# A change to a kernel

A Trainium2 kernel in Tile. Each change is traced through the code before it is run; then its result is given, and at the end why.

## The inputs

From the reference program:

~~~python
D_MODEL = 2048
BATCH = 1
SEQ = 512
DEPTH = 1
HEAD_DIM = 64
N_HEADS_SWA = 16
N_KV_SWA = 4
N_HEADS_FOX = 16
WINDOW = 128
BLOCK = 128
SWA_WIDTH = N_HEADS_SWA * HEAD_DIM
KV_WIDTH = N_KV_SWA * HEAD_DIM
FOX_WIDTH = N_HEADS_FOX * HEAD_DIM
MIX_WIDTH = SWA_WIDTH + FOX_WIDTH
IN_COLS = SWA_WIDTH + 2 * KV_WIDTH + 3 * FOX_WIDTH + N_HEADS_FOX
N_GROUPS = 4
EXPERTS_PER_GROUP = 8
N_EXPERTS = N_GROUPS * EXPERTS_PER_GROUP
TOP_K = 2
D_EXPERT = 512
MOE_BLOCK = 128
EPS = 1e-6
kernel_name = "hymba_swa_sink_fox_hier_moe_adaln"
_drawn_inputs = setup_inputs
def setup_inputs(seed: int = 0) -> dict:
    key = jax.random.key(seed)
    ks = jax.random.split(key, 20)
    f32 = jnp.float32
    L, D = DEPTH, D_MODEL
    def nrm(k, shape, s):
        return s * jax.random.normal(k, shape, f32)
    return {
        "x": nrm(ks[0], (BATCH, SEQ, D), 1.0),
        "c": nrm(ks[1], (BATCH, D), 1.0),
        "w_ada": nrm(ks[2], (L, D, 6 * D), 0.5 * D ** -0.5),
        "b_ada": nrm(ks[3], (L, 6 * D), 0.01),
        "norm_mix_g": 1.0 + nrm(ks[4], (L, D), 0.05),
        "w_in": nrm(ks[5], (L, D, IN_COLS), D ** -0.5),
        "b_forget": 4.0 + nrm(ks[6], (L, N_HEADS_FOX), 0.5),
        "sinks": nrm(ks[7], (L, N_HEADS_SWA), 1.0),
        "out_norm_swa_g": 1.0 + nrm(ks[8], (L, SWA_WIDTH), 0.05),
        "out_norm_fox_g": 1.0 + nrm(ks[9], (L, FOX_WIDTH), 0.05),
        "w_out": nrm(ks[10], (L, MIX_WIDTH, D), MIX_WIDTH ** -0.5),
        "norm_moe_g": 1.0 + nrm(ks[11], (L, D), 0.05),
        "w_group": nrm(ks[12], (L, D, N_GROUPS), D ** -0.5),
        "b_group": nrm(ks[13], (L, N_GROUPS), 0.01),
        "w_expert": nrm(ks[14], (L, D, N_EXPERTS), D ** -0.5),
        "b_expert": nrm(ks[15], (L, N_EXPERTS), 0.01),
        "w_gate": nrm(ks[16], (L, N_EXPERTS, D, D_EXPERT), D ** -0.5),
        "w_up": nrm(ks[17], (L, N_EXPERTS, D, D_EXPERT), D ** -0.5),
        "w_down": nrm(ks[18], (L, N_EXPERTS, D_EXPERT, D), D_EXPERT ** -0.5),
        "final_g": 1.0 + nrm(ks[19], (D,), 0.05),
    }
def setup_inputs(seed=0):
    import zlib
    import numpy as np
    out = dict(_drawn_inputs(seed))
    spreads = {}
    factors = {'b_ada': 3.551,
     'norm_mix_g': 2.959,
     'sinks': 13.091,
     'out_norm_swa_g': 4.308,
     'out_norm_fox_g': 4.455,
     'norm_moe_g': 2.947,
     'b_group': 8.0,
     'b_expert': 8.0}
    for name, (base, spread) in spreads.items():
        noise = np.random.default_rng([zlib.crc32(name.encode()), seed]).standard_normal(out[name].shape)
        drawn = base * np.exp(spread * noise) if base else spread * noise
        out[name] = __import__('jax').numpy.asarray(drawn.astype(out[name].dtype))
    for name, factor in factors.items():
        out[name] = (out[name] * factor).astype(out[name].dtype)
    return out
~~~

## The kernel

This version passes the check below. Parts that the changes do not touch are left out, as marked.

~~~python
from contextlib import ExitStack
from itertools import chain
import concourse.bass as bass
import concourse.tile as tile
from concourse import mybir
from concourse._compat import with_exitstack
F32 = mybir.dt.float32
F32R = mybir.dt.float32r
BF = mybir.dt.bfloat16
I32 = mybir.dt.int32
AF = mybir.ActivationFunctionType
OP = mybir.AluOpType
AX = mybir.AxisListType
T = 512
D = 2048
TB = 4
# ... lines 17 to 48 left out
):
    nc = tc.nc
    PSUM = bass.MemoryType.PSUM
    V, S, G, PE, SP = nc.vector, nc.scalar, nc.gpsimd, nc.tensor, nc.sync
# ... lines 53 to 65 left out
    big = ctx.enter_context(tc.tile_pool(name="big", bufs=1))
# ... lines 67 to 69 left out
    sb = att.enter_context(tc.tile_pool(name="start", bufs=1))
# ... lines 71 to 77 left out
    ident = big.tile([128, 128], F32, name="ident")
    G.memset(ident, 1.0)
    G.affine_select(ident, ident, pattern=[[-1, 128]], compare_op=OP.is_equal, fill=0.0, base=0,
# ... lines 81 to 90 left out
    V.tensor_scalar(csig, csig, 1.0, None, op0=OP.add)
# ... lines 92 to 105 left out
        V.scalar_tensor_tensor(dst, tmp, 1.5, dst, op0=OP.add, op1=OP.mult)
# ... lines 107 to 167 left out
    def mm3(o, lhi, llo, rhi, rlo, first, last, **kw):
        PE.matmul(o, lhi, rhi, start=first, stop=False, **kw)
        PE.matmul(o, lhi, rlo, start=False, stop=False, **kw)
        PE.matmul(o, llo, rhi, start=False, stop=last, **kw)
    hT_hi = fr.tile([128, 4, 4, T], F32R, tag="B", name="hT_hi")
    hT_lo = [big.tile([128, 4 * n, T], F32R, tag=f"C{i}", name=f"hT_lo{i}") for i, n in enumerate((3, 1))]
    def kt(ts, k, sl=slice(0, T)):
        return ts[k // 12][:, k % 12, sl]
    def proj_T(accs, hi, lo, cc, j, jj, o=0):
        for i, a in enumerate(accs):
            sl = slice(o + i * 128, o + (i + 1) * 128)
            mm3(a, hi[:, jj, sl], lo[:, jj, sl], hT_hi[:, cc, j, :], kt(hT_lo, 4 * cc + j),
                cc == 0 and j == 0, cc == 3 and j == 3)
    xt = [big.tile([128, D], F32, tag=f"A{tb}", name=f"xt{tb}") for tb in range(TB)]
    xT = [sb.tile([128, 4, T], F32, name=f"xT{i}") for i in range(4)]
    rsb = fr.tile([128, T], F32, tag="gacc1", name="rsb", bufs=1)
# ... lines 184 to 198 left out
    def columns():
        vt = ps.tile([128, 2, 24], F32, tag="tr", name="vt")
        for j in range(2):
            PE.transpose(vt[:, j, :], vrow[:, 128 * j:128 * j + 128], ident[:24, :24])
        V.tensor_copy(vecs.rearrange("p n (u j) -> p n u j", j=2), vt.rearrange("p j (n u) -> p n u j", n=3))
        gps = ps.tile([128, 16], F32, tag="tr", name="gps")
        PE.transpose(gps, grow, ident[:16, :16])
        V.tensor_copy(gout, gps)
    def begin():
        for tb in range(TB):
            SP.dma_start(xt[tb], x[tb * 128:(tb + 1) * 128, :])
        scr = fr.tile([128, 2, 1024], F32, tag="ga", name="sqscr")
        for tb in range(TB):
# ... lines 212 to 216 left out
            for i in range(4):
                tr = ps.tile([128, 4, 128], F32, tag=f"acc{(4 * tb + i) % 6}", name=f"xTp_{tb}_{i}")
                for j in range(4):
                    k = 4 * i + j
                    PE.transpose(tr[:, j, :], xt[tb][:, k * 128:(k + 1) * 128], ident)
                o = xT[i][:, :, tb * 128:(tb + 1) * 128]
# ... lines 223 to 226 left out
        V.tensor_reduce(ssx, sx2, axis=AX.X, op=OP.add)
        V.tensor_scalar(ssx, ssx, 1.0 / D, EPS, op0=OP.mult, op1=OP.add)
        rsqrt_(rsx, ssx, tsx)
    def norm_row():
        rb = ps.tile([128, T], F32, tag="tr", name="rb")
        for tb in range(TB):
            PE.matmul(rb[:, tb * 128:(tb + 1) * 128], rsx[:, tb:tb + 1].to_broadcast([128, 128]), ident,
# ... lines 234 to 243 left out
    def gemv(u0, u1):
        n = 256 * (u1 - u0)
        ks = slice(2 * u0, 2 * u1)
        per = 512 // n
        for sec, dst in ((0, shA), (1, scA)):
            gv = ps.tile([128, 512], F32, tag="gv", name=f"gv_{sec}_{u0}")[:, :n]
            cols = slice(sec * D + u0 * 256, sec * D + u1 * 256)
# ... lines 251 to 276 left out
    def make_h(u0, u1):
        for k in range(2 * u0, 2 * u1 + 1):
            if k < 2 * u1:
                v = xT[k // 4][:, k % 4, :]
                V.scalar_tensor_tensor(v, v, scA[:, k:k + 1], rsb, op0=OP.mult, op1=OP.mult)
                S.activation(hT_hi[:, k // 4, k % 4, :], v, AF.Identity, bias=shA[:, k:k + 1])
            if k > 2 * u0:
                i, j = divmod(k - 1, 4)
                V.scalar_tensor_tensor(kt(hT_lo, k - 1), xT[i][:, j, :], shA[:, k - 1:k], hT_hi[:, i, j, :].bitcast(F32),
# ... lines 286 to 306 left out
    for what in FILLS:
        for kind, i, *to in what:
            if kind == "q":
                items += cols_items(((512 + 128 * i, 128), (768 + 128 * i, 128)), True)
            elif kind == "h":
# ... lines 312 to 338 left out
        for cc in range(4):
# ... lines 340 to 357 left out
        for _ in prev:
# ... lines 359 to 367 left out
    sb = att.enter_context(tc.tile_pool(name="att", bufs=1, reuse_waits="tile"))
    tri = sb.tile([128, 128], F32, tag="k0", name="tri")
    G.memset(tri, 1.0)
    G.affine_select(tri, tri, pattern=[[1, 128]], compare_op=OP.is_ge, fill=0.0, base=0, channel_multiplier=-1)
    causal_b = sb.tile([128, 128], BF, name="causal_b")
    G.memset(causal_b, 0.0)
    G.affine_select(causal_b, causal_b, pattern=[[-1, 128]], compare_op=OP.is_ge, fill=-BIG, base=0,
                    channel_multiplier=1)
    dist = sb.tile([128, 256], BF, name="dist")
    G.iota(dist, pattern=[[-1, 256]], base=128, channel_multiplier=1, allow_small_or_imprecise_dtypes=True)
    G.affine_select(dist, dist, pattern=[[-1, 256]], compare_op=OP.is_ge, fill=BIG, base=128,
                    channel_multiplier=1)
    G.affine_select(dist, dist, pattern=[[1, 256]], compare_op=OP.is_ge, fill=BIG, base=-1,
                    channel_multiplier=-1)
    ident_b = sb.tile([128, 128], BF, name="ident_b")
    V.tensor_copy(ident_b, ident)
    HALVES = [(e, slice(64 * e, 64 * e + 64), slice(64 - 64 * e, 128 - 64 * e)) for e in range(2)]
# ... lines 385 to 397 left out
    kTa = fr.tile([128, 2, 2, T], F32R, tag="ga", name="kTa")
    kTl = [sb.tile([128, 2, T], F32R, tag=t, name=f"kTl_{t}") for t in ("q1", "l1")]
    qTa = {}
    def q_chunks(g, i):
        qTa[g, i] = big.tile([128, 2, 2, T], F32R, tag=f"A{2 + i}", name=f"qTa_{g}_{i}")
# ... lines 403 to 405 left out
    for _ in prev:
# ... lines 407 to 417 left out
    def bank(shape, name):
        return pb["pool"].tile(shape, F32, tag=pb["tag"], name=name, bufs=pb["bufs"])
    oT = [big.tile([128, 4, T], F32, tag=f"A{i}", name=f"oT{i}") for i in range(2)]
# ... lines 421 to 424 left out
    def transposed(name, evacs):
        banks = accs("acc", name)
        for q in range(8):
# ... lines 428 to 432 left out
            else:
                for i, evac in enumerate(evacs):
                    for j in range(2):
                        sl = slice(i * 128, (i + 1) * 128)
                        mm3(banks[i], hi[:, j, sl], lo[:, j, sl], hT_hi[:, 3, 2 + j, :], kt(hT_lo, 14 + j),
# ... lines 438 to 440 left out
    def natural(w, banks, evac):
        per = 512 // w
        views = []
        def mm(q, hi, lo, tb, j):
            cc, k = q // 2, 2 * (q % 2) + j
            sl = slice(tb * 128, (tb + 1) * 128)
            mm3(views[tb], hT_hi[:, cc, k, sl], kt(hT_lo, 4 * cc + k, sl), hi[:, j], lo[:, j],
# ... lines 448 to 469 left out
    def ada_side(seq, pool, btag, bn):
        def finish(sec, g, acc):
            if sec in (3, 4):
                cp = bank([128, 4], f"cm_{sec}_{g}")
# ... lines 474 to 481 left out
            else:
                sl = slice(g * 512, (g + 1) * 512)
                p = bank([128, 512], f"gr_{sec}_{g}")
# ... lines 485 to 488 left out
                held.append(lambda: S.activation(o[:, sl], p, AF.Copy))
                if not hold[0]:
                    held.pop()()
        for sec, g in seq:
# ... lines 493 to 498 left out
            for n in range(8):
                if n < 7:
                    ts.append(ada_load(sec, g, (n + 1) // 2, 2 * ((n + 1) % 2)))
                for j in range(2):
                    s = csil[:, n // 2, 2 * (n % 2) + j:2 * (n % 2) + j + 1]
                    E, a = ((V, acc), (G, acc1))[j]
                    if n == 0:
                        E.tensor_scalar(a, ts[n][:, j, :], s, None, op0=OP.mult)
                    elif j == 0:
                        V.scalar_tensor_tensor(a, ts[n][:, j, :], s, a, op0=OP.mult, op1=OP.add)
                    else:
                        S.activation(ts[n][:, j, :], ts[n][:, j, :], AF.Copy, scale=s)
                        G.tensor_add(a, a, ts[n][:, j, :])
                    yield
            G.tensor_add(acc, acc, acc1)
            if sec in (2, 5):
                (G if sec == 5 else V).tensor_add(acc[0:1, :], acc[0:1, :], brow)
# ... lines 516 to 522 left out
    cumT = fr.tile([128, T], F32R, tag="gacc1", name="cumT", bufs=1)
    pick = sb.tile([128, 16], F32R, name="pick")
    V.tensor_add(pick, ident[:, 0:16], ident[:, 32:48])
# ... lines 526 to 531 left out
        V.tensor_tensor(az, az, zf, op=OP.max)
        S.activation(az, az, AF.Exp, scale=-1.0)
        S.activation(az, az, AF.Ln, bias=1.0)
        V.tensor_scalar(zf, zf, 0.0, None, op0=OP.min)
        V.tensor_sub(zf, zf, az)
    def cumulate():
        cps = bank([128, TB, 16], "cps")
        for tb in range(TB):
# ... lines 540 to 542 left out
    def cumulated(fill):
# ... lines 544 to 548 left out
        t = bank([128, TB, 128], "cumT")
        for tb in range(TB):
            PE.transpose(t[:, tb, :], cum[:, tb, :], ident)
# ... lines 552 to 554 left out
    def finish_o(o, r, chunk, kind):
        v = oT[chunk // 4][:, chunk % 4, :]
        S.activation(v, o, AF.Copy)
        rb = bank([128, T], f"rb_{chunk}")
        for n in range(TB):
            for e in range(2):
                PE.matmul(rb[64 * e:64 * e + 64, n * 128:(n + 1) * 128], r[:, e, n:n + 1].to_broadcast([128, 64]), ident,
                          start=n == 0, stop=n == TB - 1)
        V.tensor_mul(v, v, rb)
        sq = sb.tile([128, T], F32, tag="P", name=f"sq_{chunk}", bufs=PB)
        last = chunk == 15
        if last:
            S.activation(sq, v, AF.Square)
        else:
            G.tensor_mul(sq, v, v)
        if kind not in ssq:
            ssq[kind] = sb.tile([128, T], F32, tag="ssq", name=f"ssq_{kind}", bufs=1)
            G.tensor_copy(ssq[kind], sq)
        else:
            (V if last else G).tensor_add(ssq[kind], ssq[kind], sq)
    class Unit:
        pass
    def swa_units(pairs):
        for p in pairs:
            o = pb["pool"].tile([128, T], F32, tag="o", name=f"oa_{p}")
            bias = {}
            nm = sb.tile([128, 4, 2, 4], F32, tag="nm", name=f"nma_{p}", bufs=2)
            for half in range(2):
                pts = []
                for e in range(2):
# ... lines 585 to 587 left out
                    def a1(u=u, h=h, half=half, e=e, g=g, hf=hf, bias=bias, nm=nm):
# ... lines 589 to 592 left out
                        s = bank([128, 2, 256], f"sa_{h}_{half}")
                        u.P = sb.tile([128, 2, 256], F32, tag="P", name=f"pa_{h}_{half}", bufs=PB)
                        u.w = [256 if 2 * half + b else 128 for b in range(2)]
                        for b in range(2):
                            n, w = 2 * half + b, u.w[b]
                            k0 = (n - 1) * 128 if n else 0
                            sl = slice(n * 128, (n + 1) * 128)
                            PE.matmul(s[:, b, :w], q[:, sl], k[:, k0:k0 + w], start=True, stop=False)
                            PE.matmul(s[:, b, :w], q[:, sl], kl[:, k0:k0 + w], start=False, stop=True)
# ... lines 602 to 610 left out
                    def a2(last=half and e, nm=nm):
                        if last:
                            V.tensor_add(nm[:, 1], nm[:, 1], nm[:, 2])
                            V.reciprocal(nm[:, 3], nm[:, 1])
                    def b_(u=u, h=h, half=half, pts=pts):
                        pt = sb.tile([128, 4, 128], F32, tag="PT", name=f"pta_{h}_{half}", bufs=PTB)
                        tp = bank([128, 4, 128], f"ta_{h}_{half}")
                        nb = 0
                        for b in range(2):
                            for kb in range(u.w[b] // 128):
                                PE.transpose(tp[:, nb, :], u.P[:, b, kb * 128:(kb + 1) * 128], ident)
# ... lines 622 to 624 left out
                    def c_(p=p, half=half, o=o, pts=pts, nm=nm):
                        plan = (((0, slice(0, 2), 0, 256), (1, slice(2, 3), 128, 128)) if half == 0 else
                                ((2, slice(1, 3), 256, 256), (1, slice(0, 1), 256, 128), (3, slice(3, 4), 384, 128)))
# ... lines 628 to 636 left out
    def fox_units(pairs, qk, vbs):
        for p in pairs:
            o = pb["pool"].tile([128, T], F32, tag="o", name=f"ob_{p}")
            bias = {}
            nm = sb.tile([128, 4, 2, 4], F32, tag="nm", name=f"nmb_{p}", bufs=2)
            for half in range(2):
                pts = {}
                for e in range(2):
                    for b in range(2):
                        u = Unit()
                        h = 2 * p + e
                        def pre(h=h, e=e, bias=bias):
                            bp = bank([128, T], f"bp_{h}")
                            PE.matmul(bp, pick[:, h:h + 1].to_broadcast([128, 128]), cumT, start=True, stop=True)
                            bias[e] = sb.tile([128, T], F32, tag="bias", name=f"bb_{h}", bufs=2)
                            S.activation(bias[e], bp, AF.Copy)
                        def a1(u=u, h=h, e=e, p=p, n=2 * half + b, bias=bias, nm=nm):
                            q, k, kl = qk[p]
                            sl = slice(n * 128, (n + 1) * 128)
                            w = u.w = (n + 1) * 128
                            s = bank([128, T], f"sb_{h}_{n}")
                            PE.matmul(s[:, :w], q[:, e, sl], k[:, e, :w], start=True, stop=False)
                            PE.matmul(s[:, :w], q[:, e, sl], kl[:, e, :w], start=False, stop=False)
# ... lines 660 to 665 left out
                        def a2(last=half and e and b, nm=nm):
                            if last:
                                V.reciprocal(nm[:, 3], nm[:, 1])
                        def b_(u=u, h=h, e=e, half=half, b=b, pts=pts):
# ... lines 670 to 672 left out
                            tp = bank([128, 4, 128], f"tb_{h}_{n}")
                            for kb in range(n + 1):
                                PE.transpose(tp[:, kb, :], u.P[:, kb * 128:(kb + 1) * 128], ident)
# ... lines 676 to 701 left out
        late, at = None, -1
# ... lines 703 to 739 left out
    def heads2(i):
        q, k, kl = qks[i] = [sb.tile(s, F32R, tag=f"{t}{i % 2}", name=f"{t}_{i}")
                             for t, s in (("q", [128, 2, T]), ("k", [128, 2, T]), ("l", [128, 2, T]))]
# ... lines 743 to 758 left out
    def norm_o(kind):
        sp = bank([128, TB], f"sp_{kind}")
        for tb in range(TB):
# ... lines 762 to 773 left out
    def row_of(kind):
        rp = bank([128, TB, 128], f"rp_{kind}")
        for tb in range(TB):
            PE.transpose(rp[:, tb, :], rs_o[kind][:, tb:tb + 1].to_broadcast([128, 128]), ident)
        rr = sb.tile([128, T], F32, tag="vb", name=f"rr_{kind}", bufs=2)
# ... lines 779 to 781 left out
    def spare():
        nm[0] += 1
        i = nm[0] % 3 == 0
        return sb.tile([128, T], F32, tag=("gacc", "gacc1")[i], name=f"m_{nm[0]}", bufs=2 - i)
    def mixed(k, rr):
# ... lines 787 to 789 left out
        (G if k < 8 else V).tensor_sub(kt(mx["lo"], k), m, mx["hi"][:, k, :].bitcast(F32))
    def out_kt(accs, hi, lo, n, j, tbs=range(4), first=0, last=15):
        k = 2 * n + j
        for tb in tbs:
            sl = slice(tb * 128, (tb + 1) * 128)
            mm3(accs[tb], mx["hi"][:, k, sl], kt(mx["lo"], k, sl), hi[:, j], lo[:, j], k == 0 or k == first, k == 15 or k == last)
# ... lines 796 to 798 left out
        SP.dma_start(x1[cc], x[:, cc * 512:(cc + 1) * 512].rearrange("(b p) f -> p b f", p=128))
    oacc = {}
    def out_first():
        rr = mx["rr"]
        for cc in range(3):
            oacc[cc] = accs4(f"op{cc}")
            for n in range(4):
                hi, lo = ws.get()
                if cc == 2 or n < 3:
                    for j in range(2):
                        k = 2 * n + j
                        if not cc and k + AH < 8:
                            mixed(k + AH, rr)
                        out_kt(oacc[cc], hi, lo, n, j)
                        if not cc and k in (4 - AH, 7 - AH):
                            load_x1(int(k == 7 - AH))
                        yield 2.6
                else:
                    for tb in range(TB):
                        for j in range(2):
                            out_kt(oacc[cc], hi, lo, n, j, (tb,), last=7)
                        m = spare()
                        V.tensor_mul(m, oacc[cc][tb], gates[0][:, cc * 512:(cc + 1) * 512])
                        G.tensor_add(x1[cc][:, tb, :], x1[cc][:, tb, :], m)
                        yield 1.3
    wrf = wr.rearrange("p c j e -> p (c j) e")
    def router(fill):
        for _ in side:
            pass
        while side_late:
            side_step()
        mx["hi"] = fr.tile([128, 16, T], F32R, tag="B", name="mx_hi")
        mx["lo"] = [big.tile([128, 4 * n, T], F32R, tag=f"C{i}", name=f"mx_lo{i}") for i, n in enumerate((3, 1))]
        rr = mx["rr"] = row_of("a")
        for k in range(AH):
            mixed(k, rr)
        bp = bank([128, 36], "bp")
        for k in range(16):
            PE.matmul(bp, flat(shM)[:, k:k + 1].to_broadcast([128, 128]), wrf[:, k, :], start=k == 0, stop=k == 15)
        V.tensor_add(brt, brt, bp)
        V.tensor_mul(wrf, wrf, flat(scM)[:, :, None].to_broadcast([128, 16, 36]))
    def cums(fill):
        cumulate()
        fill.take(2.6)
        cumulated(fill)
    def norm_a(fill):
        fill.take(8.0)
        norm_o("a")
    def more_o(fill):
        oT.extend(big.tile([128, 4, T], F32, tag=f"A{i}", name=f"oT{i}") for i in (2, 3))
    hooks = {2: cums, 4: more_o, 5: norm_a}
    total = lambda i: 2.56 * sum(to[0] - n if to else 8 for _, n, *to in FILLS[i])
    last6 = list(fox_units((6,), qks, vbs))
    f = attend([
        (swa_units(((0, 2), (1, 3), (4, 6), (5, 7))[i]) if i < 4 else
         fox_units((i - 4,), qks, vbs) if i < 10 else last6[:LAST], lambda i=i: Fill(fills(i), side, RATE), total(i),
         hooks.get(i))
        for i in range(11)
    ] + [(last6[LAST:] + list(fox_units((7,), qks, vbs)), lambda: Fill(out_first()), LAST_FILL, router)])
    f.take(2.6)
    norm_o("b")
    f.take(2.6)
    rr = row_of("b")
    f.take(2.6)
    mixed(8, rr)
    mixed(9, rr)
    f.drain()
    rest.close()
    pb["pool"] = pst.enter_context(tc.tile_pool(name="ps2", bufs=1, space=PSUM, reuse_waits="tile"))
    pb["tag"], pb["bufs"] = "t", 2
    for n in range(4, 7):
        hi, lo = ws.get()
        for j in range(2):
            if 2 * n + j + 2 < 16:
                mixed(2 * n + j + 2, rr)
            out_kt(oacc[2], hi, lo, n, j)
    load_x1(2)
    load_x1(3)
    att.close()
    mo = ctx.enter_context(tc.tile_pool(name="mo", bufs=1, reuse_waits="tile"))
# ... lines 879 to 884 stand in the diff
        return t.to_broadcast(shape)
    rs = sm([128, TB], "rs")
    ss3 = sm([128, TB], "ss3")
    iota = sm([128, 128], "iota")
    G.iota(iota, pattern=[[1, 128]], base=1, channel_multiplier=0, allow_small_or_imprecise_dtypes=True)
    down8 = sm([128, 8], "down8")
    G.iota(down8, pattern=[[-1, 8]], base=8, channel_multiplier=0, allow_small_or_imprecise_dtypes=True)
    off = sm([128, 2, 2, 8], "off")
    G.iota(off, pattern=[[0, 2], [SLOTS, 2], [0, 8]], base=1 - int(FAR), channel_multiplier=0,
           allow_small_or_imprecise_dtypes=True)
    before = sm([128, 128], "before", BF)
    G.memset(before, 1.0)
    G.affine_select(before, before, pattern=[[1, 128]], compare_op=OP.is_gt, fill=0.0, base=0, channel_multiplier=-1)
    ones_b = sm([128, 128], "ones_b", BF)
    G.memset(ones_b, 1.0)
    def rms_x1():
        ss = mo.tile([128, TB], F32, name="ss")
        V.scalar_tensor_tensor(ss, ss2[:, :, 3], 1.0 / D, ss3, op0=OP.mult, op1=OP.add)
        rsqrt_(rs, ss, mo.tile([128, TB], F32, name="ts_"))
    def cols_j(v, cc, tb):
        return v[cc][:, tb, :].rearrange("t (p j) -> t j p", j=4)
    class Tail:
        def __init__(self, cc, accs):
            self.cc, self.accs, self.m, self.xT = cc, accs, {}, {}
            self.last = cc == 3
            if self.last:
                self.lp4 = bank([128, TB, 36], "lp4")
        def mul(self, tb):
            sl = slice(self.cc * 512, (self.cc + 1) * 512)
            if self.last and tb % 2 == 0:
                two = big.tile([128, 2, 512], F32, tag=("whi", "wlo")[tb // 2], name=f"gx_{tb}", bufs=2)
                self.m[tb], self.m[tb + 1] = two[:, 0], two[:, 1]
            elif not self.last:
                self.m[tb] = mo.tile([128, 512], F32, tag="m", bufs=4, name=f"gx_{self.cc}_{tb}")
            m = self.m[tb]
            V.tensor_mul(m, self.accs[tb], gates[0][:, sl])
            V.tensor_add(x1[self.cc][:, tb, :], x1[self.cc][:, tb, :], m)
        def square(self, tb, scr):
            if self.last and tb == 3:
                v = x1[3][:, 3, :]
                V.tensor_tensor_reduce(scr, v, v, scale=1.0, scalar=0.0, op0=OP.mult, op1=OP.add, accum_out=ss2[:, 3, 3:4])
                return
            S.activation(scr, x1[self.cc][:, tb, :], AF.Square, accum_out=ss2[:, tb, self.cc:self.cc + 1])
        def tr(self, tb):
            name = f"x1T_{self.cc}_{tb}"
            t = pb["pool"].tile([128, 4, 128], F32, tag="op", name=name, bufs=2) if self.last else bank([128, 4, 128], name)
            xv = cols_j(x1, self.cc, tb)
            for j in range(4):
                PE.transpose(t[:, j, :], xv[:, j, :], ident)
            self.xT[tb] = mo.tile([128, 4, 128], F32, tag="m", name=f"x1Ts_{self.cc}_{tb}", bufs=4)
            if not self.last:
# ... lines 936 to 948 stand in the diff
                yield
                self.logit(tb)
                yield
    def out_last(t):
        hi, lo = ws.get()
        for tb in range(TB):
            for j in range(2):
                out_kt(t.accs, hi, lo, 7, j, (tb,))
            t.mul(tb)
            if t.last and tb == 3:
                t.square(3, t.m[3])
            if t.last and tb:
                t.tr(tb - 1)
                t.square(tb - 1, t.m[tb - 1])
                if tb > 1:
                    t.logit(tb - 2)
    side = ada_side([(5, g) for g in range(4)], mo, "m", 4)
    due = 0.0
    tail = Tail(2, oacc[2])
    out_last(tail)
    steps = iter(())
    bank6 = 4
    for cc, first in ((0, 4), (1, 4), (3, 0)):
        steps = chain(steps, tail.steps())
        ops = []
        for i in range(4):
            k = bank6 % 6
            bank6 += 1
            ops.append(ps.tile([128, 512], F32, tag=("accv", "acc")[k // 2], name=f"oq{cc}_{i}", bufs=2) if k < 4 else
                       pb["pool"].tile([128, 512], F32, tag="op", name=f"oq{cc}_{i}", bufs=2))
        tail = Tail(cc, ops)
        for n in range(first, 7):
            hi, lo = ws.get()
            for j in range(2):
                out_kt(ops, hi, lo, n, j, first=2 * first)
                if n > first or j:
                    next(steps, 0)
                    if j == 0:
                        side_step()
                due += 66 / 26.0
                while due >= 1:
                    due -= 1
                    next(side, None)
        if cc == 3:
            for _ in side:
                pass
            for _ in steps:
                pass
            V.tensor_reduce(ss3, ss2[:, :, 0:3], axis=AX.X, op=OP.add)
            V.tensor_scalar(ss3, ss3, 1.0 / D, EPS, op0=OP.mult, op1=OP.add)
        out_last(tail)
    tail.tr(3)
# ... lines 1001 to 1007 stand in the diff
    pst = ExitStack()
    ps = pst.enter_context(tc.tile_pool(name="ps3", bufs=1, space=PSUM, reuse_waits="tile"))
# ... lines 1010 to 1016 stand in the diff
        V.tensor_tensor(eq, v, bc(mx_[:, :, None], [128, TB, n]), op=OP.is_equal)
        V.tensor_mul(eq, eq, bc(down8[:, None, 8 - n:], [128, TB, n]))
        m = sm([128, TB], name + "m")
        V.tensor_reduce(m, eq, axis=AX.X, op=OP.max)
        V.tensor_tensor(eq, eq, bc(m[:, :, None], [128, TB, n]), op=OP.is_equal)
        return eq
    idle = ps.tile([128, 512], F32, tag="g", name="idle", bufs=2)
    def turn(n):
        for _ in range(n):
            PE.matmul(idle[:, :128], ident, ident, start=True, stop=True)
    turn(22)
    gl = lg[:, :, 0:4]
    gmax = sm([128, TB], "gmax")
    V.tensor_reduce(gmax, gl, axis=AX.X, op=OP.max)
    gsel = one_hot(gl, 4, gmax, "gsel")
    emul = mo.tile([128, TB, 4, 8], F32, tag="r1", name="emul")
    V.tensor_mul(emul, lg[:, :, 4:36].rearrange("p t (g e) -> p t g e", g=4), bc(gsel[:, :, :, None], [128, TB, 4, 8]))
    ein = mo.tile([128, TB, 8], F32, tag="ein", name="ein")
    V.tensor_reduce(ein, emul.rearrange("p t g e -> p t e g"), axis=AX.X, op=OP.add)
    m1 = sm([128, TB], "m1")
    V.tensor_reduce(m1, ein, axis=AX.X, op=OP.max)
    oh1 = one_hot(ein, 8, m1, "oh1")
    ein2 = mo.tile([128, TB, 8], F32, tag="ein2", name="ein2")
    V.scalar_tensor_tensor(ein2, oh1, -BIG, ein, op0=OP.mult, op1=OP.add)
    m2 = sm([128, TB], "m2")
    V.tensor_reduce(m2, ein2, axis=AX.X, op=OP.max)
    oh2 = one_hot(ein2, 8, m2, "oh2")
    oh = sm([128, TB, 8], "oh")
    V.tensor_add(oh, oh1, oh2)
    chosen_b = sm([128, TB, 4, 8], "chosen_b", BF)
    V.tensor_mul(chosen_b, bc(gsel[:, :, :, None], [128, TB, 4, 8]), bc(oh[:, :, None, :], [128, TB, 4, 8]))
    rk = ps.tile([128, TB, 32], F32, tag="g", name="rk", bufs=2)
    for tb in range(TB):
        for k in range(tb + 1):
            PE.matmul(rk[:, tb, :], before if k == tb else ones_b, chosen_b[:, k].rearrange("p g e -> p (g e)"),
                      start=k == 0, stop=k == tb)
    turn(8)
    place = sm([128, TB, 4, 8], "place")
    pf = place.rearrange("p t g e -> p t (g e)")
    V.scalar_tensor_tensor(place, chosen_b, FAR, bc(off.rearrange("p a b e -> p (a b) e")[:, None], [128, TB, 4, 8]),
                           op0=OP.mult, op1=OP.add)
    V.tensor_add(pf, pf, rk)
    slot = sm([128, TB, 2, 8], "slot")
    v1 = mo.tile([128, TB, 2, 8], F32, tag="v1", name="v1")
    place2 = place.rearrange("p t (a b) e -> p t a b e", b=2)
    def make_slots():
        p0, p1 = place2[:, :, :, 0, :], place2[:, :, :, 1, :]
        V.scalar_tensor_tensor(v1, p0, SLOTS + 0.5, p0, op0=OP.is_lt, op1=OP.mult)
        V.scalar_tensor_tensor(slot, p1, 2 * SLOTS + 0.5, p1, op0=OP.is_lt, op1=OP.mult)
        V.scalar_tensor_tensor(slot, v1, 0.0, slot, op0=OP.max, op1=OP.max)
    make_slots()
    cw = big.tile([128, 6144], F32, tag="C0", name="cw")
    XEA = cw[:, 0:2048].rearrange("p (c j s) -> p c j s", c=4, j=4)
    XEB = cw[:, 2048:5120].rearrange("p (h c j s) -> p h c j s", h=3, c=2, j=4)
    HID = cw[:, 5120:5632]
    XP = [big.tile([128, 2, 512], F32R, tag=t, name=f"xp_{t}", bufs=2) for t in ("whi", "wlo")]
    more_f = big.tile([128, 2, 512], F32, tag="whi", name="more_f", bufs=2)
    more_r = big.tile([128, 2, 512], F32R, tag="wlo", name="more_r", bufs=2)
    HT = more_f[:, 0, :].rearrange("p (f s) -> p f s", f=4)
    YT = [cw[:, 5632:6144], more_f[:, 1, :], big.tile([128, 512], F32, tag="wr", name="yt2"), HID]
    cr = big.tile([128, 4, 512], F32R, tag="C1", name="cr")
    OHS = cr[:, 0:2, :].rearrange("p a (b q s) -> p (a b) q s", b=2, q=2)
    ms = [mo.tile([128, 512], F32R, tag="m", name=f"mr{i}", bufs=4) for i in range(4)]
    YP = [(ms[2], ms[3]), (cr[:, 2, :], cr[:, 3, :])]
    nld = [0]
    def ring_tile():
        n = nld[0]
        nld[0] += 1
        if 8 <= n < 12 or 20 <= n < 24:
            return rp_.tile([128, 4, 512], F32, tag=f"x2{n % 12 - 8}", name=f"w{n}")
        k = n if n < 8 else n - 4 if n < 20 else n - 8
        return (mo, rp_)[k // 4 % 2].tile([128, 4, 512], F32, tag="w", name=f"w{n}", bufs=4)
    def wload(src, half=False):
        t = ring_tile()
        if half:
            SP.dma_start(t[:, :, 0:256], src[:, :, 0:256])
        else:
            SP.dma_start(t, src)
        return t
    def gate_up_src(w, e, cc):
# ... lines 1097 to 1101 left out
    class Pair:
        def __init__(self, n, experts, slot_col, w_col):
            self.n, self.experts, self.slot_col, self.w_col = n, experts, slot_col, w_col
        def load(self, last=False):
# ... lines 1106 to 1111 left out
            if not last:
# ... lines 1113 to 1119 left out
            if last:
                for e in range(2):
                    SP.dma_start(self.wd[3, e][:, :, 256:512], down_src(self.experts[e], 3)[:, :, 256:512])
        def oh_T(self):
            t = ps.tile([128, TB, 128], F32, tag="g", name=f"ohT_{self.n}", bufs=2)
            for tb in range(TB):
                PE.transpose(t[:, tb, :], OHS[:, tb, self.q, :].bitcast(F32), ident)
# ... lines 1127 to 1130 left out
        def gate_up(self, cc, between=None):
# ... lines 1132 to 1145 left out
        def hid_T(self):
            t = ps.tile([128, 4, 128], F32, tag="up", name=f"hT_{self.n}")
            for f in range(4):
                PE.transpose(t[:, f, :], HID[:, f * 128:(f + 1) * 128], ident)
# ... lines 1150 to 1168 left out
        def scatter4(self, dc, tbs=range(TB)):
            sl = slice(dc * 512, (dc + 1) * 512)
# ... lines 1171 to 1174 left out
            for o, tb in zip(os_, tbs):
                x2 = total(tb)[:, sl]
# ... lines 1177 to 1180 left out
        def last_y(self, i):
            c0, c1 = CHUNKS[i]
            dc, w = c0 // 512, c1 - c0
            sl = slice(c0 % 512, c0 % 512 + w)
            y = ps.tile([128, 512], F32, tag="y", name=f"y_{self.n}_{c0}", bufs=4)[:, :w]
            for k in range(4):
                for e in range(2):
                    PE.matmul(y[64 * e:64 * e + 64, :], HT[:, k, 64 * e:64 * e + 64], self.wd[dc, e][:, k, sl],
# ... lines 1189 to 1210 left out
    class Duo:
# ... lines 1212 to 1219 left out
        def choose(self):
            n = len(self.pairs)
            s = [128, TB, n, 128]
            for t in ((slice(0, 2), slice(2, 4)) if self.first else (slice(0, 4),)):
                h = [s[0], t.stop - t.start, *s[2:]]
                V.tensor_tensor(OHS[:, t, :n, :], bc(iota[:, None, None, :], h), bc(self.slots[:, t, :, None], h),
                                op=OP.is_equal)
        def split_x(self, h):
# ... lines 1228 to 1230 left out
            def block(tb):
                xv = cols_j(x1, h // 2, tb)[:, 2 * (h % 2):2 * (h % 2) + 2, :]
                s = rs[:, tb:tb + 1]
                S.activation(hi[tb], xv, AF.Identity, scale=s)
                if self.first and h == 0:
                    v = cw[:, 4096 + 256 * tb:4352 + 256 * tb].rearrange("t (j p) -> t j p", j=2)
                    S.activation(v, xv, AF.Identity, scale=s)
                    G.tensor_sub(lo[tb], v, hi[tb].bitcast(F32))
# ... lines 1239 to 1269 left out
        block, _, tb = cuts.pop(0)
# ... lines 1271 to 1274 left out
    def run_duos(duos, done=None, after=None):
        order = [(d, q) for d in duos for q in range(len(d.pairs))]
        prev = None
        for n, (duo, q) in enumerate(order):
# ... lines 1279 to 1291 left out
            elif nxt:
                nxt.choose()
                nxt.split_x(0)
            for cc in range(4):
# ... lines 1296 to 1305 left out
                elif not q and not own and cc < 3:
                    duo.gather(cc + 5)
                if prev:
                    if cc < 2 or not final:
                        prev.scatter4(cc, range(TB) if cc < 3 else range(2))
                    elif cc == 2:
# ... lines 1312 to 1314 left out
            if p.done:
                S.activation(tf[:, 0:1], rs[:, 0:1], AF.Sqrt)
# ... lines 1317 to 1336 left out
    def last_norm(cols, tb=0):
# ... lines 1338 to 1345 left out
        V.tensor_reduce(sf, sf5, axis=AX.X, op=OP.add)
        V.tensor_scalar(sf, sf, 1.0 / D, EPS, op0=OP.mult, op1=OP.add)
        rsqrt_(rf, sf, tf)
        for tb in range(TB):
            y = ring_tile()
            for h in range(2):
                sl = slice(h * 1024, (h + 1) * 1024)
                yv = flat(y)[:, sl]
                V.scalar_tensor_tensor(yv, total(tb)[:, sl], rf[:, tb:tb + 1], fg[:, sl], op0=OP.mult, op1=OP.mult)
                SP.dma_start(out[tb * 128:(tb + 1) * 128, sl], yv)
# ... lines 1356 to 1373 left out
    over = sm([128, T // SLOTS - 1], "over")
    more = sm([128, 1], "more", I32)
    def weights():
# ... lines 1377 to 1379 left out
        V.tensor_reduce(most, cntp, axis=AX.X, op=OP.max)
        V.tensor_scalar(over, iota[:, 0:T // SLOTS - 1], float(SLOTS), None, op0=OP.mult)
        V.tensor_tensor(over, over, bc(most, [128, T // SLOTS - 1]), op=OP.is_lt)
        V.tensor_reduce(most, over, axis=AX.X, op=OP.add)
        V.tensor_copy(more, most)
        gex = sm([128, TB, 4], "gex")
        V.tensor_sub(gex, gl, bc(gmax[:, :, None], [128, TB, 4]))
        S.activation(gex, gex, AF.Exp)
        gsum = sm([128, TB], "gsum")
        V.tensor_reduce(gsum, gex, axis=AX.X, op=OP.add)
# ... lines 1390 to 1395 left out
        V.tensor_scalar(w1, w2, 1.0, None, op0=OP.add)
# ... lines 1397 to 1399 left out
        wtok = mo.tile([128, TB, 8], F32, tag="ein", name="wtok")
        wtk2 = mo.tile([128, TB, 8], F32, tag="ein2", name="wtk2")
        V.tensor_mul(wtok, oh1, bc(w1[:, :, None], [128, TB, 8]))
        V.tensor_mul(wtk2, oh2, bc(w2[:, :, None], [128, TB, 8]))
# ... lines 1404 to 1407 left out
        V.tensor_mul(wpair, bc(gp[:, :, :, None], [128, TB, 2, 8]), bc(wtok[:, :, None, :], [128, TB, 2, 8]))
    run_duos(duos, last_norm, weights)
    rounds = nc.values_load(more[0:1, 0:1], min_val=0, max_val=T // SLOTS - 1)
    with tc.For_i(0, rounds, 1):
        V.tensor_scalar(place, place, -float(SLOTS), None, op0=OP.add)
        for tb in range(TB):
# ... lines 1414 to 1455 left out
~~~

## The check

Each version is built for the chip and then run in the instruction-level simulator with its race detector on. The run must end, and the outputs must be finite and agree with the reference within bounds. A version can fail by a data race, a semaphore race, a deadlock, NaN or inf, wrong values, a read of memory that it has not written, or a refusal by the build. The simulator fills memory that was never written with NaN and refuses most reads of bytes that still belong to an earlier tile. Tile gives a tile its slot at its first write; tiles of one tag take their slots in the order in which the code first writes them, while other ready work may be reordered; a deadlock over slots is found when the kernel is built. The race detector takes semaphore waits and drains, with what follows from them, as order. Queue order serves between TensorE's matmuls and transposes, except in the row-tile case below; on another engine it does not order a compute instruction's write after an earlier compute instruction's read, whatever the distance. It also counts as data races, when nothing orders them, two engines on one PSUM bank and 32-partition quadrant, reads included; two matmuls from different row tiles of one tiling mode into one bank and quadrant; and two Pool instructions in which different Q7 cores both read or both write the same 16 partitions, the cores being counted from each operand's start partition. A wait on an engine's compute instruction covers its earlier compute instructions. Most reads of SBUF or PSUM bytes last written under another tensor's name are refused, padding included.

## Change 1, to the kernel above

~~~diff
--- before.py
+++ after.py
@@ -879,6 +879,7 @@
     gm = mo.tile([128, D], F32, name="gm")
     ss2 = mo.tile([128, TB, 4], F32, name="ss2")
     lg = mo.tile([128, TB, 36], F32, name="lg")
+    lgT = mo.tile([128, T], F32, name="lgT")
     def sm(shape, name, dt=F32):
         return mo.tile(shape, dt, name=name)
     def bc(t, shape):
@@ -936,13 +937,24 @@
                 self.square(tb, flat(self.xT[tb]))
             S.activation(self.xT[tb], t, AF.Copy)
         def logit(self, tb):
-            lp = self.lp4[:, tb, :] if self.last else bank([128, 36], f"lp_{self.cc}_{tb}")
+            sl = slice(tb * 128, (tb + 1) * 128)
+            if self.last:
+                lp = self.lp4[:, tb, :]
+                for e in (0, 64):
+                    PE.matmul(lp, lgT[e:e + 36, sl], ident[e:e + 36, e:e + 36], start=e == 0, stop=False)
+                for j in range(4):
+                    PE.matmul(lp, self.xT[tb][:, j, :], wrf[:, self.cc * 4 + j, :], start=False, stop=j == 3)
+                return
+            lp = bank([128, 128], f"lp_{self.cc}_{tb}")
             for j in range(4):
-                PE.matmul(lp, self.xT[tb][:, j, :], wrf[:, self.cc * 4 + j, :], start=j == 0, stop=j == 3)
-            if self.cc == 2:
-                V.tensor_copy(lg[:, tb, :], lp)
-            elif not self.last:
-                V.tensor_add(lg[:, tb, :], lg[:, tb, :], lp)
+                e = 64 * (j % 2)
+                PE.matmul(lp[e:e + 36, :], wrf[:, self.cc * 4 + j, :], self.xT[tb][:, j, :], start=j < 2, stop=j > 1)
+            for e in (0, 64):
+                o = lgT[e:e + 36, sl]
+                if self.cc == 2:
+                    V.tensor_copy(o, lp[e:e + 36, :])
+                else:
+                    V.tensor_add(o, o, lp[e:e + 36, :])
         def steps(self):
             for tb in range(TB):
                 self.tr(tb)
@@ -1001,7 +1013,7 @@
     tail.logit(2)
     rms_x1()
     tail.logit(3)
-    V.tensor_add(lg, lg, tail.lp4)
+    V.tensor_mul(lg, tail.lp4, bc(rs[:, :, None], [128, TB, 36]))
     pst.close()
     frt.close()
     rp_ = ctx.enter_context(tc.tile_pool(name="wring", bufs=1, side="right", reuse_waits="tile"))
@@ -1010,7 +1022,6 @@
     pb["pool"], pb["tag"], pb["bufs"], hold[0] = ps, "y", 4, True
     while side_late:
         side_step()
-    V.tensor_mul(lg, lg, bc(rs[:, :, None], [128, TB, 36]))
     V.tensor_add(lg, lg, bc(brt[:, None, :], [128, TB, 36]))
     def one_hot(v, n, mx_, name):
         eq = sm([128, TB, n], name)
~~~

### Trace

1. The hunks, in order.
- Hunk 1 adds the SBUF tile `lgT` [128, 512] F32 in pool `mo`, 2 KiB per partition.
- Hunk 2 rewrites `logit`. For `cc` 2, 0, 1 the matmul operands swap, the PSUM tile `lp` becomes [128, 128], written on partitions 0..35 and 64..99, and is copied or added into `lgT`. For `cc` 3 two matmuls of `lgT` against blocks of `ident` come before the four old matmuls into `lp4[:, tb, :]`.
- Hunk 3 replaces `V.tensor_add(lg, lg, tail.lp4)` with `V.tensor_mul(lg, tail.lp4, bc(rs...))`.
- Hunk 4 removes the later multiply of `lg` by `rs`.

2. Order of the tails. `tail = Tail(2, oacc[2])` comes first. `steps = chain(steps, tail.steps())` then queues tail 2 on trip `cc` = 0, tail 0 on trip `cc` = 1 and tail 1 on trip `cc` = 3. The chain yields them in that order, so the copy branch (`self.cc == 2`) precedes the adds for every `tb`. On trip `cc` = 3, `for _ in steps: pass` drains the chain before `out_last(tail)`, whose `t.logit(tb - 2)` is the first TensorE read of `lgT`. Is `lgT` read before it is written? The copies write `lgT[0:36, sl]` and `lgT[64:100, sl]` for `tb` = 0..3, columns 0..511. Every later read names these same rows. Rows 36..63 and 100..127 stay unwritten and are never read.

3. The non-last branch, by hand. `PE.matmul(lp[e:e + 36, :], wrf[:, cc*4 + j, :], xT[tb][:, j, :], start=j < 2, stop=j > 1)`. The stationary operand is [128, 36], the moving operand [128, 128], and the output is [36, 128], which is 512 bytes inside one bank.
- j = 0: e = 0, start, partitions 0..35, quadrants 0 and 1.
- j = 1: e = 64, start, partitions 64..99, quadrants 2 and 3.
- j = 2: e = 0, accumulates, stop.
- j = 3: e = 64, accumulates, stop.

Does the start at j = 1 clear the bits of the group opened at j = 0? The Trainium skill, "PSUM — Partial Sum Buffer", states that a first matmul clears bits over the bank on the 32-partition quadrants it writes, ⌈36/32⌉·32 = 64 partitions from the output's first one. The j = 1 clear covers 64..127 and leaves 0..63 alone. Both groups sum correctly. All four matmuls read SBUF partitions 0..127, so they differ in column tile only and not in row tile.

4. The evacuation. `V.tensor_copy(o, lp[e:e + 36, :])` and `V.tensor_add(o, o, lp[e:e + 36, :])` take one PSUM input each, F32, starting at partition 0 or 64 on both sides. Each reads 36 × 128 elements that the matmuls wrote. The add has one SBUF input, so no pair of SBUF inputs starts in different quadrants. The neighbours on VectorE are the other half of the same pair, on disjoint partitions, and the add on a later tail follows the earlier write of the same `lgT` bytes through the semaphores Tile places. After three tails rows 0..35 hold the even `j` terms and rows 64..99 the odd ones.

5. The last branch, values. For e = 0 the stationary operand is `lgT[0:36, sl]` ([36, 128]) and the moving operand `ident[0:36, 0:36]`, giving [128, 36], the transpose of the even part. For e = 64, `ident[64:100, 64:100]` is again a 36 × 36 identity, and both operands start at partition 64. `start=e == 0` opens the group, and the e = 64 matmul and four `xT` matmuls accumulate, with `stop=j == 3`. The sum covers all 16 chunks, equal to the old `lg + lp4`.

6. The written-bits of `lp4`. The tile is [128, 4, 36] F32, 576 bytes, one bank, with `tb` at columns 0, 36, 72, 108. The start for `tb` = 1 clears the bits of the whole bank, but the group of `tb` = 0 is closed by then, because `logit` issues all six matmuls together. Data of closed groups stays. The calls `logit(0)` and `logit(1)` come from `out_last` at `tb` = 2 and 3, and `logit(2)`, `logit(3)` follow the loop, so all 144 columns are written before hunk 3 reads them.

7. The two `lgT` matmuls, as row tiles. Both contract over 36 partitions, less than 128, so each occupies part of the array's rows. The Trainium skill, "TensorE: Matmul & The Clock Gate", states that the row of the tile position follows the start partition of the operands in SBUF. That gives row 0 for e = 0 and row 64 for e = 64. With equal shapes the two share one tiling mode. Both write `lp = self.lp4[:, tb, :]`, partitions 0..127 of one bank, the same 36 columns, all four quadrants. They are adjacent on the TensorE queue: `for e in (0, 64)` has nothing between them.

8. Does anything order them? Within one tile, Tile serializes two engines on one bank, while two TensorE instructions get queue order only. The check does not accept queue order across row tiles and counts two matmuls from different row tiles of one tiling mode into one bank and quadrant as a data race. The PSUM page of the Trainium skill says that different row tiles may not access one bank together and that software must synchronize them. Could a wait on the inputs serve? The e = 64 matmul waits at most on VectorE's last add into `lgT[64:100, sl]`. That add belongs to tail 1, is issued before `out_last`, and depends on nothing the e = 0 matmul does. No drain or semaphore wait on the e = 0 matmul is printed. The pair is unordered, first at `logit(0)` inside `out_last` at `tb` = 2, and again for `tb` = 1, 2, 3.

9. Hunks 3 and 4. `rs` is written by `rsqrt_(rs, ss, ...)` in `rms_x1()`, called two lines above the new multiply. The multiply has one PSUM input and one broadcast SBUF input, and it is now the first write of `lg`, whole, before `V.tensor_add(lg, lg, bc(brt...))` reads it. It still stands before `pst.close()`. The removed multiply carried waits only on `lg` and `rs`, which the new line takes over. The product (sum × `rs`) + `brt` is unchanged.

10. Space and slots. `lp` grows from 144 to 512 bytes and still fills one bank of tag "t" with `bufs` 2, where `lp4` holds one slot as before. Each `lp` is released by its two VectorE reads, which wait on no PSUM slot. SBUF grows by 2 KiB while `mo` lives; several pools are in lines left out, so the total cannot be formed.

11. Weighing. Values, written-bits, first writes and slots all close. The fault that remains is the pair of 36-row matmuls at rows 0 and 64 into one bank of `lp4`, present on every schedule since it rests on queue order alone. A refusal for SBUF space or for the 36-partition operands would come earlier, at the build, but no printed line shows one. The forecast is a data race at the first `logit` of the last tail.

Verdict before the run: it fails with a data race (chance of passing: 7 in 100).

### Result

The version failed with a data race.

~~~text
PsumBankConflict: PSUM bank conflict (core 0): PE WRITE(lp4_7732) and the earlier PE WRITE(lp4_7732) both use PSUM bank 6, partitions 0-31, and nothing orders them: the earlier instruction is PE instruction #4494 and engine PE is only synchronized with PE instructions through #4479. PSUM collision: two Tensor Engine matmuls from different row tiles (stationary operands at SBUF partitions 0 and 64, tiling mode 64x128) write the same PSUM bank quadrant (partitions 0-127 and 0-127) without ordering. The PE array runs different row tiles of one tiling mode concurrently; on trn2 this is NRT error 1004 (PSUM_COLLISION) at 4 or more fp32 columns per matmul and silently wrong sums at 1-2 columns.
Prior Instruction I-8189 :  PE Matmult out=[dt.float32@lp4_7732_set:[[144, 128], [1, 36]]] in=[dt.float32@ident_75_set:[[128, 36], [1, 36]], dt.float32@lgT_7240_set:[[512, 36], [1, 128]]] start_tensor_calc=True stop_tensor_calc=False tile_size=(64, 128) tile_position=(0, 0) 
Current Instruction I-8190 :  PE Matmult out=[dt.float32@lp4_7732_set:[[144, 128], [1, 36]]] in=[dt.float32@ident_75_set+8256:[[128, 36], [1, 36]], dt.float32@lgT_7240_set+32768:[[512, 36], [1, 128]]] start_tensor_calc=False stop_tensor_calc=False tile_size=(64, 128) tile_position=(64, 0) 
~~~

## Trying a fix

Steps 7 and 8 found this fault: I-8189 and I-8190 are the two `lgT` matmuls into `lp4_7732`, bank 6, at tile positions (0, 0) and (64, 0) of mode 64x128. Both must contract over all 128 partitions, which needs the unwritten rows of `lgT` zeroed.

~~~diff
--- before.py
+++ after.py
@@ -881,4 +881,5 @@
     lg = mo.tile([128, TB, 36], F32, name="lg")
     lgT = mo.tile([128, T], F32, name="lgT")
+    G.memset(lgT, 0.0)
     def sm(shape, name, dt=F32):
         return mo.tile(shape, dt, name=name)
@@ -942,5 +943,5 @@
                 lp = self.lp4[:, tb, :]
                 for e in (0, 64):
-                    PE.matmul(lp, lgT[e:e + 36, sl], ident[e:e + 36, e:e + 36], start=e == 0, stop=False)
+                    PE.matmul(lp, lgT[:, sl], ident[:, e:e + 36], start=e == 0, stop=False)
                 for j in range(4):
                     PE.matmul(lp, self.xT[tb][:, j, :], wrf[:, self.cc * 4 + j, :], start=False, stop=j == 3)
~~~

Both matmuls now span all 128 rows, like the four after them, so no pair of row tiles remains and queue order serves. `ident[:, 0:36]` and `ident[:, 64:100]` still pick the same rows, and the zeros keep NaN out of the sum. No byte is added. Tile orders the Pool memset before the VectorE copies. The remaining risk is a later fault hidden by this one, such as in the new multiply into `lg`; it looks small. Chance of passing: 89 in 100.

The patched version passed the check.

The run confirms that the patch cures the fault in the simulator; the patched version was not run on a chip. "Both must contract over all 128 partitions" is too strong: a wait on the first matmul's completion before the second would also order the pair, and one matmul over all 128 rows against a combined identity would leave no pair. No run tested the wait. No run tested `G.memset(lgT, 0.0)` alone.

## Why change 1 failed

The deciding rule is in the Trainium skill, "PSUM — Partial Sum Buffer": different row tiles must not access one bank at once, and software must synchronize them. A chip would be harmed too: that page measured error 1004 at 4 or more fp32 columns per matmul, and these write 36. Before the change the matmuls of `logit` all contracted over 128 partitions, one row tile, so queue order served.

The trace in hindsight. Steps 7 and 8 decided it, and they hold. The failing output pattern, with no column offset, fits `tb` = 0, the first `logit` of the last tail, as forecast. The doubts of steps 10 and 11, SBUF space and the 36-partition operands, are settled because the failing version was built and simulated. Step 10 rested on left-out pools and said so. The value checks of steps 3, 4 and 9 agree with the patched version, which keeps those lines and passes.

To carry over. When a change adds matmuls that contract over fewer than 128 partitions, compare the start partitions of their operands. Two of one tiling mode at different row tiles must not write the same PSUM bank and quadrant with only queue order between them.
